# A change to a kernel

A Trainium2 kernel in Tile for eight cores. Each change is traced through the code before it is run; then its result is given, and at the end why.

## The inputs

From the reference program:

~~~python
D_MODEL = 1024
BATCH = 1
SEQ = 512
DEPTH = 2
N_A = DEPTH // 2
N_B = DEPTH - N_A
CONV_WIDTH = 31
N_HEADS = 8
HEAD_DIM = 64
V_DIM = 2 * HEAD_DIM
QK_WIDTH = 2 * N_HEADS * HEAD_DIM
V_WIDTH = N_HEADS * V_DIM
N_BUCKETS = 32
MAX_DISTANCE = 128
Q_BLOCK = 128
N_EXPERTS = 16
N_GROUPS = 4
EXPERTS_PER_GROUP = N_EXPERTS // N_GROUPS
TOP_K = 2
D_EXPERT = 512
ALPHA = (2.0 * DEPTH) ** 0.25
BETA = (8.0 * DEPTH) ** -0.25
LN_EPS = 1e-5
kernel_name = "yoco_conformer_diffattn_grouped_moe"
_drawn_inputs = setup_float32
def setup_float32(seed: int = 0) -> dict:
    key = jax.random.key(0)
    ks = jax.random.split(key, 32)
    nrm = jax.random.normal
    D, f32 = D_MODEL, jnp.float32
    w_kv_k = nrm(ks[9], (D, QK_WIDTH), f32) * D ** -0.5
    w_kv_v = nrm(ks[10], (D, V_WIDTH), f32) * D ** -0.5 * BETA
    return {
        "x": nrm(ks[0], (BATCH, SEQ, D), f32),
        "a_w_pw1": nrm(ks[1], (N_A, D, 2 * D), f32) * D ** -0.5,
        "a_b_pw1": 0.02 * nrm(ks[2], (N_A, 2 * D), f32),
        "a_w_dw": nrm(ks[3], (N_A, CONV_WIDTH, D), f32) * CONV_WIDTH ** -0.5,
        "a_b_dw": 0.02 * nrm(ks[4], (N_A, D), f32),
        "a_ln_g": 1.0 + 0.02 * nrm(ks[5], (N_A, D), f32),
        "a_ln_b": 0.02 * nrm(ks[6], (N_A, D), f32),
        "a_w_pw2": nrm(ks[7], (N_A, D, D), f32) * D ** -0.5 * BETA,
        "a_b_pw2": 0.02 * nrm(ks[8], (N_A, D), f32),
        "w_kv": jnp.concatenate([w_kv_k, w_kv_v], axis=1),
        "b_w_q": nrm(ks[11], (N_B, D, QK_WIDTH), f32) * D ** -0.5,
        "b_lambda": 0.1 * nrm(ks[12], (N_B, 4, HEAD_DIM), f32),
        "b_subln_g": 1.0 + 0.02 * nrm(ks[13], (N_B, V_DIM), f32),
        "b_w_o": nrm(ks[14], (N_B, V_WIDTH, D), f32) * V_WIDTH ** -0.5 * BETA,
        "rel_bias": 0.5 * nrm(ks[15], (N_BUCKETS, N_HEADS), f32),
        "ln_mix_g": 1.0 + 0.02 * nrm(ks[16], (DEPTH, D), f32),
        "ln_mix_b": 0.02 * nrm(ks[17], (DEPTH, D), f32),
        "ln_ffn_g": 1.0 + 0.02 * nrm(ks[18], (DEPTH, D), f32),
        "ln_ffn_b": 0.02 * nrm(ks[19], (DEPTH, D), f32),
        "router_w": nrm(ks[20], (D, N_EXPERTS), f32) * D ** -0.5,
        "router_bias": 0.01 * nrm(ks[21], (N_EXPERTS,), f32),
        "moe_w_gate": nrm(ks[22], (DEPTH, N_EXPERTS, D, D_EXPERT), f32) * D ** -0.5,
        "moe_w_up": nrm(ks[23], (DEPTH, N_EXPERTS, D, D_EXPERT), f32) * D ** -0.5,
        "moe_w_down": nrm(ks[24], (DEPTH, N_EXPERTS, D_EXPERT, D), f32) * D_EXPERT ** -0.5 * BETA,
    }
def setup_float32(seed=0):
    import zlib
    import numpy as np
    out = dict(_drawn_inputs(seed))
    spreads = {}
    factors = {'a_b_pw1': 3.638, 'b_subln_g': 4.482}
    for name, (base, spread) in spreads.items():
        noise = np.random.default_rng([zlib.crc32(name.encode()), seed]).standard_normal(out[name].shape)
        drawn = base * np.exp(spread * noise) if base else spread * noise
        out[name] = __import__('jax').numpy.asarray(drawn.astype(out[name].dtype))
    for name, factor in factors.items():
        out[name] = (out[name] * factor).astype(out[name].dtype)
    return out
def setup_inputs():
    return {k: jnp.asarray(v).astype(jnp.bfloat16) for k, v in setup_float32(0).items()}
~~~

## The kernel

This version passes the check below. Parts that the changes do not touch are left out, as marked.

~~~python
import math
import numpy as np
import ml_dtypes
from concourse import mybir
import concourse.bass as bass
BF = mybir.dt.bfloat16
F32 = mybir.dt.float32
I32 = mybir.dt.int32
ALU = mybir.AluOpType
ACTF = mybir.ActivationFunctionType
AX = mybir.AxisListType
ENG = mybir.EngineType
GROUPS = [list(range(8))]
EPS = 1e-5
ALPHA = 4.0 ** 0.25
LAM_INIT = 0.8 - 0.6 * math.exp(-0.3)
CW = 31
def input_shard_spec():
    c8 = ("core_a", "core_b", "hbm")
    return {
        "a_w_dw": (None, None, c8),
        "a_b_dw": (None, c8),
        "moe_w_gate": (None, c8, None, None),
        "moe_w_up": (None, c8, None, None),
        "moe_w_down": (None, c8, None, None),
    }
def _bucket(n):
    n = np.maximum(n, 0)
    nf = np.maximum(n, 1).astype(np.float32)
    large = 16 + (np.log(nf / np.float32(16)) / np.float32(math.log(8.0)) * np.float32(16)).astype(np.int32)
    large = np.minimum(large, 31)
    return np.where(n < 16, n, large)
def _consts():
    p = np.arange(128)
    ident = np.eye(128, dtype=np.float32)
    flip = ident[:, ::-1].copy()
    iota = np.tile(p[None, :], (128, 1)).astype(np.float32)
# ... lines 38 to 52 left out
    cb = np.concatenate([ident, id2, flip, iota, tri, oh], axis=1).astype(ml_dtypes.bfloat16)
# ... lines 54 to 57 left out
    cf = np.concatenate([ident, mp, np.tile(ntie, (128, 1))], axis=1).astype(np.float32)
    return cb, cf
def kernel(tc, ins, outs):
    nc = tc.nc
    PE, DVE, ACT, POOL, SP = nc.tensor, nc.vector, nc.scalar, nc.gpsimd, nc.sync
    cb_np, cf_np = _consts()
    cb_d = nc.inline_tensor(cb_np, name="const_bf")
    cf_d = nc.inline_tensor(cf_np, name="const_f32")
    rv_d = nc.dram_tensor("rvec_scratch", [1, 384], BF)
    with tc.sbuf_pool(name="w", bufs=1) as wp, tc.sbuf_pool(name="a", bufs=1) as ap, \
            tc.sbuf_pool(name="t", bufs=2) as tp, tc.psum_pool(name="ps", bufs=7) as pp, tc.psum_pool(name="pj", bufs=1) as pj, \
            tc.manual_schedule(engines={ENG.PE, ENG.Activation, ENG.DVE, ENG.SP}):
        def bank(dt=F32):
            return pp.tile([128, 512 if dt == F32 else 1024], dt, tag="ps", name="ps")
        def coll(*parts, **kw):
            with tc.collective(replica_groups=GROUPS, shared_outs=[o for o, _ in parts], sems=len(parts)) as cc:
                incs = [cc.remote_dma_broadcast_einops(o, i, remote_sem=recv, **kw) for recv, (o, i) in zip(cc.sems, parts)]
                for recv, inc, (o, _) in zip(cc.sems, incs, parts):
                    cc.wait_inc(recv, inc, acquire=[o])
        def after(dma, ins):
            tc.add_manual_dep(dma.ins, ins.ins.name, mybir.DependencyInfo(mybir.DependencyClass.Sync, mybir.DependencyReason.DATA),
                              reason="bulk load stays behind the exchange")
        def rsqrt(out, v, n):
            va = tp.tile([128, n], F32, name="rq_a")
            vb = tp.tile([128, n], F32, name="rq_b")
            t = tp.tile([128, n], F32, name="rq_t")
            DVE.tensor_scalar(out.bitcast(I32), v.bitcast(I32), -0.5, float(0x5F1FFFF9), ALU.mult, ALU.add)
            DVE.tensor_scalar(va[:], v, -0.703952253, None, ALU.mult)
            DVE.tensor_scalar(vb[:], v, -0.5, None, ALU.mult)
            for w, c in ((va, 0.703952253 * 2.38924456), (vb, 1.5)):
                if n == 1:
                    DVE.scalar_tensor_tensor(t[:], out, w[:], out, ALU.mult, ALU.mult)
                else:
                    DVE.tensor_tensor(t[:], out, out, ALU.mult)
                    DVE.tensor_tensor(t[:], t[:], w[:], ALU.mult)
                DVE.scalar_tensor_tensor(out, t[:], c, out, ALU.add, ALU.mult)
        cb = wp.tile([128, 960], BF, name="cb")
        cf = wp.tile([128, 272], F32, name="cf")
        ident, id2 = cb[:, 0:128], cb[:, 128:192]
        flip, iota, tri = (cb[:, 192 + i * 128:320 + i * 128] for i in range(3))
        oh = cb[0:32, 576:960]
        identf = cf[:, 0:128]
        mpair = cf[:, 128:256]
        ntie = cf[:, 256:272]
        rows = wp.tile([64, 128], BF, name="rows")
        rows2 = wp.tile([48, 128], BF, name="rows2")
        wpa = wp.tile([128, 8, 128], BF, tag="wq", name="wpa")
        wpg = wp.tile([128, 8, 128], BF, tag="wk", name="wpg")
        xT = wp.tile([128, 8, 512], BF, tag="x8", name="xT")
        NR = 32 + 2 + 1
        for hf in range(2):
            SP.dma_start_transpose(out=xT[:, :, hf * 256:(hf + 1) * 256], in_=ins["x"][0, hf * 256:(hf + 1) * 256, :])
        ACT.dma_start(out=cb[:, 0:192], in_=cb_d[:, 0:192])
        pida = ACT.partition_id()
        w1 = ins["a_w_pw1"][0, :, :].rearrange("(k p) c -> p k c", p=128)
        ACT.dma_start(out=wpg[:], in_=w1[:, :, bass.ds(pida * 128 + 1024, 128)])
        DVE.memset(rows[0:32, :], 0.0)
        ACT.dma_start(out=rows[32:34, :], in_=ins["a_b_pw1"][0, :].rearrange("(j c) -> j c", j=2)[:, bass.ds(pida * 128, 128)])
        ACT.dma_start(out=rows[0:31, :], in_=ins["a_w_dw"][0, :, :])
        ACT.dma_start(out=rows[34:35, :], in_=ins["a_b_dw"][:, :])
        ACT.dma_start(out=wpa[:], in_=w1[:, :, bass.ds(pida * 128, 128)])
        ACT.dma_start(out=cb[:, 192:960], in_=cb_d[:, 192:960])
        actw = wp.tile([128, 1], F32, name="actw")
        DVE.memset(actw[:], 0.0)
        ACT.activation(actw[:], actw[:], ACTF.Tanh)
        pid = SP.partition_id()
        SP.dma_start(out=cf[:], in_=cf_d[:, :])
        xh = wp.tile([128, 512], BF, name="xh")
        for h in range(2):
            SP.dma_start(out=xh[h * 64:(h + 1) * 64, :], in_=ins["x"][0, bass.ds(pid * 64, 64), h * 512:(h + 1) * 512])
        def bvec(src, name):
            t = wp.tile([128, 512], BF, name=name)
            for h in range(2):
                SP.dma_start(out=t[h * 64:(h + 1) * 64, :], in_=src[h * 512:(h + 1) * 512].unsqueeze(0).broadcast_to((64, 512)))
            return t
        for i, nm in enumerate(("ln_mix_g", "ln_mix_b")):
            SP.dma_start(out=rows2[i * 16:(i + 1) * 16, :], in_=ins[nm][:, :].rearrange("l (k p) -> (l k) p", k=8))
        for i, nm in enumerate(("a_ln_g", "a_ln_b")):
            SP.dma_start(out=rows2[32 + i * 8:40 + i * 8, :], in_=ins[nm][0, :].rearrange("(k p) -> k p", k=8))
        wrb = wp.tile([128, 8, 16], BF, name="wrb")
        SP.dma_start(out=wrb[:], in_=ins["router_w"][:, :].rearrange("(k p) e -> p k e", p=128))
        rbb = wp.tile([64, 16], BF, name="rbb")
        SP.dma_start(out=rbb[:], in_=ins["router_bias"][:].unsqueeze(0).broadcast_to((64, 16)))
        wp2 = wp.tile([128, 8, 1024], BF, tag="wbig", name="wp2")
        w2v = ins["a_w_pw2"][0, :, :].rearrange("(k p) c -> p k c", p=128)
        for q in range(2):
            SP.dma_start(out=wp2[:, q * 4:(q + 1) * 4, :], in_=w2v[:, q * 4:(q + 1) * 4, :])
        bp2 = bvec(ins["a_b_pw2"][0, :], "bp2")
        lnw = {}
        def lnvec(nm, l):
            lnw[nm, l] = (bvec(ins[nm + "_g"][l, :], f"{nm}g{l}"), bvec(ins[nm + "_b"][l, :], f"{nm}b{l}"))
        lnvec("ln_mix", 0)
        relb = wp.tile([32, 1], BF, name="relb")
        SP.dma_start(out=relb[:], in_=ins["rel_bias"][:, bass.ds(pid, 1)])
        lamt = wp.tile([128, 4, 64], BF, name="lamt")
        SP.dma_start(out=lamt[:].rearrange("p a b -> p (a b)"), in_=ins["b_lambda"][0, :, :].rearrange("a b -> (a b)").unsqueeze(0).broadcast_to((128, 256)))
        sgb = wp.tile([128, 128], BF, name="sgb")
        SP.dma_start(out=sgb[:], in_=ins["b_subln_g"][0, :].unsqueeze(0).broadcast_to((128, 128)))
        mw = {}
        def moe_load(l, e, which, dep=None):
            for nm in which:
                key = {"g": "moe_w_gate", "u": "moe_w_up", "d": "moe_w_down"}[nm]
                t = wp.tile([128, 4, 1024] if nm == "d" else [128, 8, 512], BF, tag=f"w{nm}{e}", name=f"w{nm}")
                mw[l, e, nm] = t
                for q in range(2):
                    n = t.shape[1] // 2
                    d = SP.dma_start(out=t[:, q * n:(q + 1) * n, :],
                                     in_=ins[key][l, e, :, :].rearrange("(k p) c -> p k c", p=128)[:, q * n:(q + 1) * n, :])
                    if dep is not None:
                        after(d, dep)
        onesm = wp.tile([128, 128], BF, name="onesm")
        DVE.memset(onesm[:], 1.0 / 1024.0)
        ones1 = wp.tile([64, 128], BF, name="ones1")
        DVE.memset(ones1[:], 1.0)
        c8t = wp.tile([64, 128], BF, name="c8t")
        DVE.memset(c8t[:], 8.0)
        onesf = wp.tile([128, 64], F32, name="onesf")
        POOL.memset(onesf[:], 1.0)
        junk = wp.tile([128, 512], BF, name="junk")
        POOL.memset(junk[:], 0.0)
        jps = pj.tile([128, 512], F32, name="jps")
        def warm(n):
            for _ in range(n):
                PE.matmul(jps[:], junk[:, 0:128], junk[:], start=True, stop=True)
        warm(9)
        cv = wp.tile([128, NR], F32, name="cv")
        hb = wp.tile([128, 33], F32, name="hb")
        dg = ap.tile([128, 2, 16, 64], BF, tag="Pm", name="dg")
        ba, bdw = cv[:, 32:33], cv[:, 34:35]
        def channel_vectors():
            psr = bank(BF)
            PE.transpose(psr[:, 0:NR], rows[0:NR, :], ident[0:NR, 0:NR])
            for h in range(2):
                PE.transpose(psr[h * 64:(h + 1) * 64, 64:96], rows[0:32, (1 - h) * 64:(2 - h) * 64], ident[0:32, 0:32])
            DVE.tensor_scalar(hb[:, 32:33], psr[:, 33:34], 0.5, None, ALU.mult)
            DVE.tensor_copy(cv[:], psr[:, 0:NR])
            for g in range(2):
                me, ot = slice(g * 64, g * 64 + 64), slice(64 - g * 64, 128 - g * 64)
                DVE.tensor_scalar(hb[me, g * 16:(g + 1) * 16], psr[me, 0:32:2], 0.5, None, ALU.mult)
                DVE.tensor_scalar(hb[ot, g * 16:(g + 1) * 16], psr[ot, 65:96:2], 0.5, None, ALU.mult)
            for g, eng in ((0, DVE), (1, POOL)):
                eng.tensor_tensor(dg[:, g], id2.unsqueeze(1).broadcast_to((128, 16, 64)),
                                  hb[:, g * 16:(g + 1) * 16].unsqueeze(2).broadcast_to((128, 16, 64)), ALU.mult)
        G = [wp.tile([128, 32 + 512], BF, name=f"G{g}") for g in range(2)]
        for g in range(2):
            POOL.memset(G[g][:, 0:32], 0.0)
        channel_vectors()
        for hf in range(2):
            ts = slice(hf * 256, (hf + 1) * 256)
            pg = bank()
            pa = bank()
            for k in range(8):
                PE.matmul(pg[:, 0:256], wpg[:, k, :], xT[:, k, ts], start=k == 0, stop=k == 7)
            for k in range(8):
                pw1_last = PE.matmul(pa[:, 0:256], wpa[:, k, :], xT[:, k, ts], start=k == 0, stop=k == 7)
            th = tp.tile([128, 256], F32, name="th")
            ACT.activation(th[:], pg[:, 0:256], ACTF.Tanh, bias=hb[:, 32:33], scale=0.5)
            aa = tp.tile([128, 256], F32, name="aa")
            ACT.activation(aa[:], pa[:, 0:256], ACTF.Identity, bias=ba)
            for g in range(2):
                me, ot = slice(g * 64, g * 64 + 64), slice(64 - g * 64, 128 - g * 64)
                o = 32 + hf * 256
                DVE.scalar_tensor_tensor(G[g][me, o:o + 256], th[me, :], 1.0, aa[me, :], ALU.add, ALU.mult)
                (POOL.tensor_copy if g else DVE.tensor_copy)(G[g][ot, o - 1:o + 255], G[g][me, o:o + 256])
        hc = ap.tile([128, 512], BF, name="hc")
        for hf in range(2):
            pc = bank()
            for m in range(16):
                for g in range(2):
                    o = 2 + 2 * m + hf * 256
                    rs = slice(g * 64, g * 64 + 64) if m == 15 else slice(0, 128)
                    PE.matmul(pc[g * 64:(g + 1) * 64, 0:256], dg[rs, g, m, :], G[g][rs, o:o + 256], start=m == 0, stop=m == 15,
                              skip_group_check=True)
            ACT.activation(hc[:, hf * 256:(hf + 1) * 256], pc[:, 0:256], ACTF.Identity, bias=bdw)
        wrf = wp.tile([128, 8, 16], F32, name="wrf")
        POOL.tensor_copy(wrf[:], wrb[:])
        prw = bank(BF)
        PE.transpose(prw[:, 0:48], rows2[:], ident[0:48, 0:48])
        gbc = wp.tile([128, 48], F32, name="gbc")
        DVE.tensor_copy(gbc[:], prw[:, 0:48])
        gw = wp.tile([128, 4, 8, 16], F32, name="gw")
        gws = wp.tile([128, 64], F32, name="gws")
        uc = wp.tile([64, 64], F32, name="uc")
        def router_gain():
            for i in range(4):
                POOL.tensor_tensor(gw[:, i], wrf[:], gbc[:, i * 8:(i + 1) * 8].unsqueeze(2).broadcast_to((128, 8, 16)), ALU.mult)
            DVE.tensor_reduce(gws[:].rearrange("p (i e) -> p i e", i=4), gw[:].rearrange("p i k e -> p i e k"), AX.X, ALU.add)
        def router_rows():
            puc = bank()
            PE.matmul(puc[0:64, 0:64], onesf[:], gws[:], start=True, stop=True)
            DVE.tensor_copy(uc[:], puc[0:64, 0:64])
        res1 = ap.tile([128, 512], F32, tag="res1", name="res1")
        DVE.scalar_tensor_tensor(res1[:], xh[:], ALPHA, bp2[:], ALU.mult, ALU.add)
        hr = ap.tile([128, 8, 64], BF, name="hr")
        coll((hr[:], hc[:].rearrange("p (s f) -> p s f", s=8)), rearrange="R p S f -> S p R f")
        hsq = ap.tile([128, 8, 64], BF, name="hsq")
# ... lines 254 to 259 left out
        for k in range(8):
            PE.matmul(pst[:, 64:128], onesm[:], hsq[:, k, :], start=k == 0, stop=k == 7)
        warm(11)
        msq = ap.tile([128, 64], F32, name="msq")
        ACT.activation(msq[:], pst[:, 0:64], ACTF.Square)
        mv = ap.tile([128, 64], F32, name="mvc")
        DVE.tensor_copy(mv[:], pst[:, 0:64])
        z = ap.tile([128, 8, 64], F32, tag="x3", name="z")
        for q in range(2):
            ks = slice(q * 4, (q + 1) * 4)
            POOL.tensor_tensor(z[:, ks, :], hr[:, ks, :], mv[:].unsqueeze(1).broadcast_to((128, 4, 64)), ALU.subtract)
            zi = POOL.tensor_tensor(z[:, ks, :], z[:, ks, :], gbc[:, 32 + q * 4:36 + q * 4].unsqueeze(2).broadcast_to((128, 4, 64)), ALU.mult)
        nv = ap.tile([128, 64], F32, name="nvc")
        DVE.scalar_tensor_tensor(nv[:], pst[:, 64:128], EPS, msq[:], ALU.add, ALU.subtract)
        rsd = ap.tile([128, 64], F32, name="rsd")
        rsqrt(rsd[:], nv[:], 64)
        zt = ap.tile([128, 8, 64], F32, tag="x2", name="zt")
        hn = ap.tile([128, 8, 64], BF, name="hn")
# ... lines 278 to 287 left out
        def proj_h(src, w):
            ps = bank()
            for k in range(8):
                for h in range(2):
                    PE.matmul(ps[h * 64:(h + 1) * 64, :], src[:, k, :], w[:, k, h * 512:(h + 1) * 512], start=k == 0, stop=k == 7)
            return ps
        def ln_h(ps, psc, resid, rsc, gb, name, router=None, heat=0):
            y = tp.tile([128, 512], F32, name="y")
            st = tp.tile([128, 4], F32, name="st")
            sq = tp.tile([128, 512], BF, name="sq")
# ... lines 298 to 307 left out
            if router is not None:
# ... lines 309 to 311 left out
                xtf = ap.tile([128, 4, 128], F32, tag="res1", name="xtf")
# ... lines 313 to 316 left out
            t = tp.tile([128, 512], F32, name="lt")
            nm = tp.tile([128, 1], F32, name="lnm")
            ms = tp.tile([128, 1], F32, name="lms")
            var = tp.tile([128, 1], F32, name="var")
            rs = tp.tile([128, 1], F32, name="rs")
# ... lines 322 to 334 left out
            if router is not None:
# ... lines 336 to 340 left out
                nl = tp.tile([64, 16], F32, name="nl")
                DVE.scalar_tensor_tensor(nl[:], uc[:, router * 16:(router + 1) * 16], nm[0:64, :], pl[0:64, 0:16], ALU.mult, ALU.add)
                DVE.scalar_tensor_tensor(nl[:], nl[:], rs[0:64, :], uc[:, (router + 2) * 16:(router + 3) * 16], ALU.mult, ALU.add)
            xb = ap.tile([128, 512], BF, tag="xb", name="xb")
            for c in range(2):
                DVE.scalar_tensor_tensor(xb[:, c * 256:(c + 1) * 256], t[:, c * 256:(c + 1) * 256], rs[:], gb[1][:, c * 256:(c + 1) * 256], ALU.mult, ALU.add)
            def fp32():
                x = ap.tile([128, 512], F32, tag=name, name=name)
                DVE.scalar_tensor_tensor(x[:], t[:], rs[:], gb[1][:], ALU.mult, ALU.add)
                return x
            return xb, fp32, nl
        def late_loads(dep):
            wqv = ins["b_w_q"][0, :, :].rearrange("(k p) c -> p k c", p=128)
            wkv = ins["w_kv"][:, :].rearrange("(k p) c -> p k c", p=128)
            L["wo"] = wp.tile([128, 8, 1024], BF, tag="wbig", name="wo")
            for n in ("wq", "wk", "wv"):
                L[n] = wp.tile([128, 8, 128], BF, tag=n, name=n)
            L["lnf0"] = lnvec("ln_ffn", 0)
            for s in range(2):
                after(SP.dma_start(out=L["wq"][:, :, s * 64:(s + 1) * 64], in_=wqv[:, :, bass.ds(pid * 64 + s * 512, 64)]), dep)
                after(SP.dma_start(out=L["wk"][:, :, s * 64:(s + 1) * 64], in_=wkv[:, :, bass.ds(pid * 64 + s * 512, 64)]), dep)
            after(SP.dma_start(out=L["wv"][:], in_=wkv[:, :, bass.ds(pid * 128 + 1024, 128)]), dep)
            for q in range(2):
                after(SP.dma_start(out=L["wo"][:, q * 4:(q + 1) * 4, :],
                                   in_=ins["b_w_o"][0, :, :].rearrange("(k p) c -> p k c", p=128)[:, q * 4:(q + 1) * 4, :]), dep)
            lnvec("ln_mix", 1)
            lnvec("ln_ffn", 1)
        L = {}
        A = {}
        def attn_prep():
            prv = bank()
            PE.matmul(prv[0:1, 0:384], relb[:], oh, start=True, stop=True)
            rvec = wp.tile([1, 384], BF, name="rvec")
            DVE.tensor_copy(rvec[:], prv[0:1, 0:384])
            DVE.memset(rvec[:, 256:384], -30000.0)
            SP.dma_start(out=rv_d[:, :], in_=rvec[:])
            bt = [wp.tile([128, 128], BF, name=f"bt{i}") for i in range(2)]
            for i in range(2):
                src = bass.AP(tensor=rv_d, offset=128 * (1 - i), ap=[[1, 128], [1, 128]])
                SP.dma_start(out=bt[i][:], in_=src)
            sel2 = wp.tile([2, 2, 128], BF, name="sel2")
            for s in range(2):
                DVE.tensor_copy(sel2[:, s, :], ident[0:2, s:s + 1].broadcast_to((2, 128)))
            lp = wp.tile([128, 2, 64], F32, name="lp")
            l4 = lamt[:].rearrange("p (a b) f -> p a b f", b=2)
            DVE.tensor_tensor(lp[:], l4[:, :, 0, :], l4[:, :, 1, :], ALU.mult)
            ls = wp.tile([128, 2], F32, name="ls")
            DVE.tensor_reduce(ls[:], lp[:], AX.X, ALU.add)
            ACT.activation(ls[:], ls[:], ACTF.Exp)
            lam = wp.tile([128, 1], F32, name="lam")
            DVE.tensor_tensor(lam[:], ls[:, 0:1], ls[:, 1:2], ALU.subtract)
            DVE.tensor_scalar(lam[:], lam[:], LAM_INIT, None, ALU.add)
            sg = wp.tile([128, 128], F32, name="sg")
            DVE.tensor_scalar(sg[:], sgb[:], 1.0 - LAM_INIT, None, ALU.mult)
            A.update(bt=bt, sel2=sel2, lam=lam, sg=sg)
        def moe(xb, fp32, nl, l):
            xg = wp.tile([128, 8, 512], BF, tag="x8", name="xg")
            coll((xg[:], xb[:]), repeat="R p f -> S p R f")
            ex = tp.tile([64, 16], F32, name="ex")
            ACT.activation(ex[:], nl[:], ACTF.Exp, scale=-1.0)
            DVE.tensor_scalar(ex[:], ex[:], 1.0, None, ALU.add)
            aff = tp.tile([64, 16], F32, name="aff")
            DVE.reciprocal(aff[:], ex[:])
            sel = tp.tile([64, 16], F32, name="sel")
            DVE.tensor_tensor(sel[:], aff[:], rbb[:], ALU.add)
            s4 = sel[:].rearrange("p (g e) -> p g e", g=4)
            dd = tp.tile([64, 4, 4, 4], F32, name="dd")
            DVE.tensor_tensor(dd[:], s4.unsqueeze(2).broadcast_to((64, 4, 4, 4)), s4.unsqueeze(3).broadcast_to((64, 4, 4, 4)), ALU.subtract)
            nt = ntie[0:64, :].rearrange("p (e j) -> p e j", e=4)
            DVE.tensor_tensor(dd[:], dd[:], nt.unsqueeze(1).broadcast_to((64, 4, 4, 4)), ALU.is_gt)
            rank = tp.tile([64, 16], F32, name="rank")
            DVE.tensor_reduce(rank[:].rearrange("p (g e) -> p g e", g=4), dd[:], AX.X, ALU.add)
            s2 = tp.tile([64, 16], F32, name="s2")
            DVE.scalar_tensor_tensor(s2[:], rank[:], 1.5, sel[:], ALU.is_lt, ALU.mult)
            gsc = tp.tile([64, 4], F32, name="gsc")
            DVE.tensor_reduce(gsc[:], s2[:].rearrange("p (g e) -> p g e", g=4), AX.X, ALU.add)
            gd = tp.tile([64, 4, 4], F32, name="gd")
            DVE.tensor_tensor(gd[:], gsc[:].unsqueeze(1).broadcast_to((64, 4, 4)), gsc[:].unsqueeze(2).broadcast_to((64, 4, 4)), ALU.subtract)
            DVE.tensor_tensor(gd[:], gd[:], nt, ALU.is_gt)
            gr = tp.tile([64, 4], F32, name="gr")
            DVE.tensor_reduce(gr[:], gd[:], AX.X, ALU.add)
            afs = tp.tile([64, 16], F32, name="afs")
            DVE.scalar_tensor_tensor(afs[:], rank[:], 1.5, aff[:], ALU.is_lt, ALU.mult)
            g0 = tp.tile([64, 16], F32, name="g0")
            gs = tp.tile([64, 1], F32, name="gs")
            DVE.scalar_tensor_tensor(g0[:].rearrange("p (g e) -> p g e", g=4), gr[:].unsqueeze(2).broadcast_to((64, 4, 4)), 0.5,
                                     afs[:].rearrange("p (g e) -> p g e", g=4), ALU.is_lt, ALU.mult, accum_out=gs[:])
            DVE.reciprocal(gs[:], gs[:])
            gsnd = ap.tile([64, 8, 2], F32, name=f"gsnd{l}")
            DVE.tensor_scalar(gsnd[:].rearrange("p s e -> p (s e)"), g0[:], gs[:], None, ALU.mult)
            grcv = ap.tile([64, 8, 2], F32, name=f"grcv{l}")
            coll((grcv[:], gsnd[:]), rearrange="R p S f -> S p R f")
            x = fp32()
            mk = ap.tile([64, 8, 2], BF, tag="mk", name="mk")
# ... lines 435 to 444 left out
            pos = ap.tile([128, 16], F32, tag="pos", name="pos")
            DVE.tensor_copy(pos[:], ppos[:, 0:16])
            ghl = ap.tile([64, 8, 2, 2], BF, tag="ghl", name="ghl")
# ... lines 448 to 450 left out
            cm = ap.tile([128, 1], F32, tag="cm", name="cm")
            ci = ap.tile([1, 1], I32, name=f"ci{l}")
            dsn = [ap.tile([128, 8, 256], BF, tag=f"dsn{c}", name="dsn") for c in range(2)]
            def one_pass(q):
                pq = pos
                if q:
                    pq = tp.tile([128, 16], F32, name="posq")
                    DVE.tensor_scalar(pq[:], pos[:], -128.0 * q, None, ALU.add)
                Pm = ap.tile([128, 8, 2, 128], BF, tag="Pm", name="Pm")
# ... lines 460 to 478 left out
                xgt = ap.tile([128, 8, 256], BF, tag="xgt", name="xgt")
# ... lines 480 to 485 left out
                for e in range(2):
# ... lines 487 to 495 left out
                    t1 = tp.tile([128, 512], F32, name="t1")
                    ACT.activation(t1[:], pg[:], ACTF.Tanh, scale=0.5)
                    DVE.scalar_tensor_tensor(t1[:], t1[:], 1.0, pg[:], ALU.add, ALU.mult)
                    h_ = ap.tile([128, 4, 128], BF, tag=f"hm{e}", name=f"hm{e}")
# ... lines 500 to 511 left out
                gsl0 = tp.tile([128, 4], F32, name="gsl0")
                DVE.tensor_copy(gsl0[:], pgs[:, 0:4])
                gsl = ap.tile([128, 2], F32, tag="gsl", name="gsl")
                DVE.tensor_tensor(gsl[:], gsl0[:, 0:4:2], gsl0[:, 1:4:2], ALU.add)
                DVE.tensor_scalar(gsl[:], gsl[:], 0.5, None, ALU.mult)
                PT = ap.tile([128, 2, 8, 64], BF, tag="PT", name="PT")
# ... lines 518 to 521 left out
                for e in range(2):
                    wd = mw[l, e, "d"]
                    y_ = ap.tile([128, 1024], BF, tag=f"ym{e}", name=f"ym{e}")
# ... lines 525 to 535 left out
                for c in range(2):
                    for s2_ in range(4):
                        pc = bank()
                        for s in range(2):
                            S = s2_ * 2 + s
# ... lines 541 to 552 left out
            def tail_onehot(base):
                pq = tp.tile([128, 16], F32, name="posq")
                DVE.tensor_scalar(pq[:], pos[:], -float(base), None, ALU.add)
                Pm = ap.tile([128, 8, 2, 64], BF, tag="Pm2", name="Pm2")
                for r in range(0, 8, 4):
                    DVE.tensor_tensor(Pm[:, r:r + 4].rearrange("p r e s -> p (r e) s"), iota[:, 0:64].unsqueeze(1).broadcast_to((128, 8, 64)),
                                      pq[:, 2 * r:2 * r + 8].unsqueeze(2).broadcast_to((128, 8, 64)), ALU.is_equal)
                return Pm
            def tail_gather(Pm):
# ... lines 562 to 568 left out
                xgt = ap.tile([128, 8, 128], BF, tag="xgt2", name="xgt2")
# ... lines 570 to 573 left out
            def tail_hidden(xgt):
                pg, pu = bank(), bank()
                for w, p in (("g", pg), ("u", pu)):
                    for k in range(8):
                        for e in range(2):
                            PE.matmul(p[e * 64:(e + 1) * 64, :], xgt[:, k, e * 64:(e + 1) * 64], mw[l, e, w][:, k, :], start=k == 0, stop=k == 7)
                t1 = tp.tile([128, 512], F32, name="t1")
                ACT.activation(t1[:], pg[:], ACTF.Tanh, scale=0.5)
                DVE.scalar_tensor_tensor(t1[:], t1[:], 1.0, pg[:], ALU.add, ALU.mult)
                hm = ap.tile([128, 512], BF, tag="hmt", name="hm2")
                DVE.tensor_tensor(hm[:], t1[:], pu[:], ALU.mult)
                return hm
            def tail_slots(Pm):
# ... lines 587 to 593 left out
                gsl = ap.tile([128, 2], F32, tag="gsl2", name="gsl2")
# ... lines 595 to 597 left out
                PT = ap.tile([128, 8, 64], BF, tag="PT2", name="PT2")
                DVE.tensor_copy(PT[:].rearrange("p r t -> p (r t)"), ppt[:, 0:512])
                return gsl, PT
            def tail_turn(hm):
                pht = bank(BF)
                for dt in range(4):
                    PE.transpose(pht[:, dt * 128:(dt + 1) * 128], hm[:, dt * 128:(dt + 1) * 128], ident)
                hT = ap.tile([128, 4, 128], BF, tag="hT", name="hT")
                ACT.copy(hT[:].rearrange("p a b -> p (a b)"), pht[:, 0:512])
                return hT
            def tail_down(hT, gsl):
                y_ = ap.tile([128, 1024], BF, tag="ymt", name="y2")
# ... lines 610 to 639 left out
            def beyond_192():
                with tc.If(rv > 192):
                    tail_pass(192)
                    with tc.If(rv > 256):
                        one_pass(2)
                        one_pass(3)
# ... lines 646 to 652 left out
            rc = [ap.tile([128, 8, 256], BF, tag=f"rc{c}", name="rc") for c in range(2)]
# ... lines 654 to 660 left out
        x2b, x2f, _ = ln_h(pm0, None, x1, ALPHA, lnw["ln_ffn", 0], "x2", heat=6)
        p2t = [bank(BF) for _ in range(2)]
        xa = []
        x2t = ap.tile([128, 2, 256], BF, name="x2t")
        for c in range(2):
# ... lines 666 to 668 left out
            xa.append(wp.tile([128, 8, 2, 2, 64], BF, tag=f"xa{c}", name="xa"))
        warm(9)
        coll(*[(xa[c][:].rearrange("p r j h t -> p r (j h t)"), x2t[:, c, :]) for c in range(2)], repeat="R p f -> S p R f")
        x2 = x2f()
        pq, pk, pv = bank(), bank(), bank()
        def v_part(c, jj):
            for j, h in ((jj, 0), (jj, 1)):
                k = h * 4 + c * 2 + j
                for tt in range(4):
                    for th_ in range(2):
                        PE.matmul(pv[th_ * 64:(th_ + 1) * 64, tt * 128:(tt + 1) * 128], xa[c][:, 2 * tt + th_, j, h, :], L["wv"][:, k, :],
                                  start=c + j + h + tt == 0, stop=c * j * h == 1, skip_group_check=True)
        for c in range(2):
            for w, p in ((L["wq"], pq), (L["wk"], pk)):
# ... lines 683 to 692 left out
        qT = ap.tile([128, 512], BF, name="qT")
        kT = ap.tile([128, 512], BF, name="kT")
        vv = ap.tile([128, 4, 130], BF, name="vv")
        POOL.memset(vv[:, :, 128:130], 1.0)
        ACT.mul(qT[:], pq[:], 0.125)
        DVE.tensor_copy(kT[:], pk[:])
        bt, sel2, lam, sg = A["bt"], A["sel2"], A["lam"], A["sg"]
        hd = [slice(0, 64), slice(64, 128)]
        blk = [slice(i * 128, (i + 1) * 128) for i in range(4)]
        nmx = ap.tile([128, 8], F32, name="nmx")
        o_ = ap.tile([128, 4, 128], F32, name="o_")
        ssq = ap.tile([128, 4], F32, name="ssq")
        order = (3, 2, 1, 0)
        def scores(i):
            n = (i + 1) * 128
            pss = [bank() for _ in range(2)]
            for s in range(2):
                PE.matmul(pss[s][:, 0:n], qT[hd[s], blk[i]], kT[hd[s], 0:n], start=True, stop=False, skip_group_check=True)
            for s in range(2):
                PE.matmul(pss[s][:, blk[i]], flip, bt[0][:], start=False, stop=i == 0, skip_group_check=True)
                if i:
                    PE.matmul(pss[s][:, blk[i - 1]], flip, bt[1][:], start=False, stop=True, skip_group_check=True)
            for s in range(2):
                DVE.tensor_reduce(nmx[:, 2 * i + s:2 * i + s + 1], pss[s][:, 0:n], AX.X, ALU.max, negate=True)
        def probs(i):
            n = (i + 1) * 128
            pst_ = [bank() for _ in range(2)]
            for j in range(i + 1):
                for s in range(2):
                    PE.matmul(pst_[s][:, blk[j]], kT[hd[s], blk[j]], qT[hd[s], blk[i]], start=j == 0, stop=False, skip_group_check=True)
            for s in range(2):
                PE.matmul(pst_[s][:, blk[i]], bt[0][:], flip, start=False, stop=False, skip_group_check=True)
                if i:
                    PE.matmul(pst_[s][:, blk[i - 1]], bt[1][:], flip, start=False, stop=False, skip_group_check=True)
            return pst_
        def exps(i, pst_):
            n = (i + 1) * 128
            pm = bank()
            PE.transpose(pm[0:2, 0:128], nmx[:, 2 * i:2 * i + 2], identf)
            nmT = tp.tile([2, 128], BF, name="nmT")
            ACT.copy(nmT[:], pm[0:2, 0:128])
            et = []
            for s in range(2):
                PE.matmul(pst_[s][:, 0:n], sel2[:, s, :], nmT[:].unsqueeze(1).broadcast_to((2, i + 1, 128)), start=False, stop=True, skip_group_check=True)
                e_ = tp.tile([128, 512], BF, name=f"e{s}")
                ACT.activation(e_[:, 0:n], pst_[s][:, 0:n], ACTF.Exp)
                et.append(e_)
            return et
        def values(i, et):
            po = bank()
            for s in range(2):
                for j in range(i + 1):
                    PE.matmul(po[:, s * 256:s * 256 + 130], et[s][:, blk[j]], vv[:, j, :], start=j == 0, stop=j == i, skip_group_check=True)
            rr = tp.tile([128, 2], F32, name="rr")
            DVE.reciprocal(rr[:], po[:, 128:512:256])
            DVE.tensor_tensor(rr[:, 1:2], rr[:, 1:2], lam[:], ALU.mult)
            t2 = tp.tile([128, 128], F32, name="at2")
            DVE.tensor_scalar(t2[:], po[:, 256:384], rr[:, 1:2], None, ALU.mult)
            DVE.scalar_tensor_tensor(o_[:, i, :], po[:, 0:128], rr[:, 0:1], t2[:], ALU.mult, ALU.subtract)
            sq = tp.tile([128, 128], BF, name="osq")
            if i:
                ACT.activation(sq[:], o_[:, i, :], ACTF.Square, accum_out=ssq[:, i:i + 1])
            else:
                DVE.scalar_tensor_tensor(sq[:], o_[:, i, :], 1.0, o_[:, i, :], ALU.mult, ALU.mult, accum_out=ssq[:, i:i + 1])
        pf = bank(BF)
        ofT = ap.tile([128, 512], BF, name="ofT")
        def norm(lo, hi):
            n = hi - lo
            vs = tp.tile([128, 4], F32, name="ovs")
            DVE.tensor_scalar(vs[:, 0:n], ssq[:, lo:hi], 1.0 / 128.0, EPS, ALU.mult, ALU.add)
            rsv = tp.tile([128, 4], F32, name="orsv")
            rsqrt(rsv[:, 0:n], vs[:, 0:n], n)
            for i in range(lo, hi):
                of = tp.tile([128, 128], BF, name="of")
                DVE.scalar_tensor_tensor(of[:], o_[:, i, :], rsv[:, i - lo:i - lo + 1], sg[:], ALU.mult, ALU.mult)
                PE.transpose(pf[:, blk[i]], of[:], ident)
                if i % 2:
                    (ACT.copy if i == 1 else DVE.tensor_copy)(ofT[:, (i - 1) * 128:(i + 1) * 128], pf[:, (i - 1) * 128:(i + 1) * 128])
        scores(3)
        scores(2)
        v_part(1, 1)
        ACT.copy(vv[:, :, 0:128], pv[:].rearrange("p (a b) -> p a b", a=4))
        t3 = probs(3)
        e3 = exps(3, t3)
        scores(1)
        t2_ = probs(2)
        e2 = exps(2, t2_)
        scores(0)
        t1_ = probs(1)
        values(3, e3)
        e1 = exps(1, t1_)
        t0_ = probs(0)
        values(2, e2)
        e0 = exps(0, t0_)
        values(1, e1)
        values(0, e0)
        warm(9)
        norm(0, 4)
        warm(5)
        oT = ap.tile([128, 8, 64], BF, name="oT")
        coll((oT[:], ofT[:].rearrange("p (s f) -> p s f", s=8)), rearrange="R p S f -> S p R f")
        pm1, x3, _ = moe(*ln_h(proj_h(oT, L["wo"]), None, x2, ALPHA, lnw["ln_mix", 1], "x3", router=1), 1)
        x4, _, _ = ln_h(pm1, None, x3, ALPHA, lnw["ln_ffn", 1], "x4")
        xo = [ap.tile([128, 8, 256], BF, tag=f"rc{c}", name="xo") for c in range(2)]
        coll(*[(xo[c][:], x4[:, c * 256:(c + 1) * 256]) for c in range(2)], repeat="R p f -> S p R f")
        for c in range(2):
            for h in range(2):
                (ACT if h else SP).dma_start(out=outs[0][0, :, h * 512 + c * 256:h * 512 + (c + 1) * 256].rearrange("(r t) f -> t r f", r=8),
                             in_=xo[c][h * 64:(h + 1) * 64, :, :])
~~~

## The check

Each version is built for the chip and then run in the instruction-level simulator with its race detector on. The run must end, and the outputs must be finite and agree with the reference within bounds. A version can fail by a data race, a semaphore race, a deadlock, NaN or inf, wrong values, a read of memory that it has not written, or a refusal by the build. The simulator fills memory that was never written with NaN and refuses most reads of bytes that still belong to an earlier tile. Tile gives a tile its slot at its first write; tiles of one tag take their slots in the order in which the code first writes them, while other ready work may be reordered; a deadlock over slots is found when the kernel is built. The race detector takes semaphore waits and drains, with what follows from them, as order. Queue order serves between TensorE's matmuls and transposes, except in the row-tile case below; on another engine it does not order a compute instruction's write after an earlier compute instruction's read, whatever the distance. It also counts as data races, when nothing orders them, two engines on one PSUM bank and 32-partition quadrant, reads included; two matmuls from different row tiles of one tiling mode into one bank and quadrant; and two Pool instructions in which different Q7 cores both read or both write the same 16 partitions, the cores being counted from each operand's start partition. A wait on an engine's compute instruction covers its earlier compute instructions. Most reads of SBUF or PSUM bytes last written under another tensor's name are refused, padding included.

## Change 1, to the kernel above

~~~diff
--- before.py
+++ after.py
@@ -100,26 +100,28 @@
         mpair = cf[:, 128:256]
         ntie = cf[:, 256:272]
         rows = wp.tile([64, 128], BF, name="rows")
-        rows2 = wp.tile([48, 128], BF, name="rows2")
+        rows2 = wp.tile([49, 128], BF, name="rows2")
+        junk = wp.tile([128, 512], BF, name="junk")
         wpa = wp.tile([128, 8, 128], BF, tag="wq", name="wpa")
         wpg = wp.tile([128, 8, 128], BF, tag="wk", name="wpg")
         xT = wp.tile([128, 8, 512], BF, tag="x8", name="xT")
         NR = 32 + 2 + 1
         for hf in range(2):
             SP.dma_start_transpose(out=xT[:, :, hf * 256:(hf + 1) * 256], in_=ins["x"][0, hf * 256:(hf + 1) * 256, :])
-        ACT.dma_start(out=cb[:, 0:192], in_=cb_d[:, 0:192])
         pida = ACT.partition_id()
         w1 = ins["a_w_pw1"][0, :, :].rearrange("(k p) c -> p k c", p=128)
+        DVE.memset(junk[:], 0.0)
+        DVE.memset(rows[0:32, :], 0.0)
         ACT.dma_start(out=wpg[:], in_=w1[:, :, bass.ds(pida * 128 + 1024, 128)])
-        DVE.memset(rows[0:32, :], 0.0)
+        POOL.dma_start(out=cb[:, 0:192], in_=cb_d[:, 0:192])
+        POOL.dma_start(out=rows[0:31, :], in_=ins["a_w_dw"][0, :, :])
+        POOL.dma_start(out=rows[34:35, :], in_=ins["a_b_dw"][:, :])
         ACT.dma_start(out=rows[32:34, :], in_=ins["a_b_pw1"][0, :].rearrange("(j c) -> j c", j=2)[:, bass.ds(pida * 128, 128)])
-        ACT.dma_start(out=rows[0:31, :], in_=ins["a_w_dw"][0, :, :])
-        ACT.dma_start(out=rows[34:35, :], in_=ins["a_b_dw"][:, :])
         ACT.dma_start(out=wpa[:], in_=w1[:, :, bass.ds(pida * 128, 128)])
-        ACT.dma_start(out=cb[:, 192:960], in_=cb_d[:, 192:960])
         actw = wp.tile([128, 1], F32, name="actw")
         DVE.memset(actw[:], 0.0)
         ACT.activation(actw[:], actw[:], ACTF.Tanh)
+        ACT.dma_start(out=cb[:, 192:960], in_=cb_d[:, 192:960])
         pid = SP.partition_id()
         SP.dma_start(out=cf[:], in_=cf_d[:, :])
         xh = wp.tile([128, 512], BF, name="xh")
@@ -134,6 +136,7 @@
             SP.dma_start(out=rows2[i * 16:(i + 1) * 16, :], in_=ins[nm][:, :].rearrange("l (k p) -> (l k) p", k=8))
         for i, nm in enumerate(("a_ln_g", "a_ln_b")):
             SP.dma_start(out=rows2[32 + i * 8:40 + i * 8, :], in_=ins[nm][0, :].rearrange("(k p) -> k p", k=8))
+        SP.dma_start(out=rows2[48:49, :], in_=ins["b_subln_g"][:, :])
         wrb = wp.tile([128, 8, 16], BF, name="wrb")
         SP.dma_start(out=wrb[:], in_=ins["router_w"][:, :].rearrange("(k p) e -> p k e", p=128))
         rbb = wp.tile([64, 16], BF, name="rbb")
@@ -151,8 +154,6 @@
         SP.dma_start(out=relb[:], in_=ins["rel_bias"][:, bass.ds(pid, 1)])
         lamt = wp.tile([128, 4, 64], BF, name="lamt")
         SP.dma_start(out=lamt[:].rearrange("p a b -> p (a b)"), in_=ins["b_lambda"][0, :, :].rearrange("a b -> (a b)").unsqueeze(0).broadcast_to((128, 256)))
-        sgb = wp.tile([128, 128], BF, name="sgb")
-        SP.dma_start(out=sgb[:], in_=ins["b_subln_g"][0, :].unsqueeze(0).broadcast_to((128, 128)))
         mw = {}
         def moe_load(l, e, which, dep=None):
             for nm in which:
@@ -173,13 +174,11 @@
         DVE.memset(c8t[:], 8.0)
         onesf = wp.tile([128, 64], F32, name="onesf")
         POOL.memset(onesf[:], 1.0)
-        junk = wp.tile([128, 512], BF, name="junk")
-        POOL.memset(junk[:], 0.0)
         jps = pj.tile([128, 512], F32, name="jps")
         def warm(n):
             for _ in range(n):
                 PE.matmul(jps[:], junk[:, 0:128], junk[:], start=True, stop=True)
-        warm(9)
+        warm(11)
         cv = wp.tile([128, NR], F32, name="cv")
         hb = wp.tile([128, 33], F32, name="hb")
         dg = ap.tile([128, 2, 16, 64], BF, tag="Pm", name="dg")
@@ -201,15 +200,18 @@
         G = [wp.tile([128, 32 + 512], BF, name=f"G{g}") for g in range(2)]
         for g in range(2):
             POOL.memset(G[g][:, 0:32], 0.0)
+        def pw1(hf, w):
+            p = bank()
+            for k in range(8):
+                PE.matmul(p[:, 0:256], w[:, k, :], xT[:, k, hf * 256:(hf + 1) * 256], start=k == 0, stop=k == 7)
+            return p
+        pgs_ = [pw1(0, wpg)]
         channel_vectors()
+        pas_ = [pw1(0, wpa)]
+        pgs_.append(pw1(1, wpg))
+        pas_.append(pw1(1, wpa))
         for hf in range(2):
-            ts = slice(hf * 256, (hf + 1) * 256)
-            pg = bank()
-            pa = bank()
-            for k in range(8):
-                PE.matmul(pg[:, 0:256], wpg[:, k, :], xT[:, k, ts], start=k == 0, stop=k == 7)
-            for k in range(8):
-                pw1_last = PE.matmul(pa[:, 0:256], wpa[:, k, :], xT[:, k, ts], start=k == 0, stop=k == 7)
+            pg, pa = pgs_[hf], pas_[hf]
             th = tp.tile([128, 256], F32, name="th")
             ACT.activation(th[:], pg[:, 0:256], ACTF.Tanh, bias=hb[:, 32:33], scale=0.5)
             aa = tp.tile([128, 256], F32, name="aa")
@@ -232,9 +234,9 @@
         wrf = wp.tile([128, 8, 16], F32, name="wrf")
         POOL.tensor_copy(wrf[:], wrb[:])
         prw = bank(BF)
-        PE.transpose(prw[:, 0:48], rows2[:], ident[0:48, 0:48])
-        gbc = wp.tile([128, 48], F32, name="gbc")
-        DVE.tensor_copy(gbc[:], prw[:, 0:48])
+        PE.transpose(prw[:, 0:49], rows2[:], ident[0:49, 0:49])
+        gbc = wp.tile([128, 49], F32, name="gbc")
+        DVE.tensor_copy(gbc[:], prw[:, 0:49])
         gw = wp.tile([128, 4, 8, 16], F32, name="gw")
         gws = wp.tile([128, 64], F32, name="gws")
         uc = wp.tile([64, 64], F32, name="uc")
@@ -390,8 +392,8 @@
             lam = wp.tile([128, 1], F32, name="lam")
             DVE.tensor_tensor(lam[:], ls[:, 0:1], ls[:, 1:2], ALU.subtract)
             DVE.tensor_scalar(lam[:], lam[:], LAM_INIT, None, ALU.add)
-            sg = wp.tile([128, 128], F32, name="sg")
-            DVE.tensor_scalar(sg[:], sgb[:], 1.0 - LAM_INIT, None, ALU.mult)
+            sg = wp.tile([128, 1], F32, name="sg")
+            DVE.tensor_scalar(sg[:], gbc[:, 48:49], 1.0 - LAM_INIT, None, ALU.mult)
             A.update(bt=bt, sel2=sel2, lam=lam, sg=sg)
         def moe(xb, fp32, nl, l):
             xg = wp.tile([128, 8, 512], BF, tag="x8", name="xg")
@@ -702,41 +704,50 @@
         nmx = ap.tile([128, 8], F32, name="nmx")
         o_ = ap.tile([128, 4, 128], F32, name="o_")
         ssq = ap.tile([128, 4], F32, name="ssq")
-        order = (3, 2, 1, 0)
+        def pair(i):
+            n = (i + 1) * 128
+            if i > 1:
+                return [bank()[:, 0:n] for _ in range(2)]
+            b = bank()
+            return [b[:, s * n:(s + 1) * n] for s in range(2)]
         def scores(i):
             n = (i + 1) * 128
-            pss = [bank() for _ in range(2)]
+            pss = pair(i)
             for s in range(2):
-                PE.matmul(pss[s][:, 0:n], qT[hd[s], blk[i]], kT[hd[s], 0:n], start=True, stop=False, skip_group_check=True)
+                PE.matmul(pss[s], qT[hd[s], blk[i]], kT[hd[s], 0:n], start=i > 1 or s == 0, stop=False, skip_group_check=True)
             for s in range(2):
                 PE.matmul(pss[s][:, blk[i]], flip, bt[0][:], start=False, stop=i == 0, skip_group_check=True)
                 if i:
                     PE.matmul(pss[s][:, blk[i - 1]], flip, bt[1][:], start=False, stop=True, skip_group_check=True)
             for s in range(2):
-                DVE.tensor_reduce(nmx[:, 2 * i + s:2 * i + s + 1], pss[s][:, 0:n], AX.X, ALU.max, negate=True)
+                DVE.tensor_reduce(nmx[:, 2 * i + s:2 * i + s + 1], pss[s], AX.X, ALU.max, negate=True)
         def probs(i):
-            n = (i + 1) * 128
-            pst_ = [bank() for _ in range(2)]
+            pst_ = pair(i)
             for j in range(i + 1):
                 for s in range(2):
-                    PE.matmul(pst_[s][:, blk[j]], kT[hd[s], blk[j]], qT[hd[s], blk[i]], start=j == 0, stop=False, skip_group_check=True)
+                    PE.matmul(pst_[s][:, blk[j]], kT[hd[s], blk[j]], qT[hd[s], blk[i]], start=j == 0 and (i > 1 or s == 0), stop=False, skip_group_check=True)
             for s in range(2):
                 PE.matmul(pst_[s][:, blk[i]], bt[0][:], flip, start=False, stop=False, skip_group_check=True)
                 if i:
                     PE.matmul(pst_[s][:, blk[i - 1]], bt[1][:], flip, start=False, stop=False, skip_group_check=True)
             return pst_
-        def exps(i, pst_):
+        def turn_max(i):
+            PE.transpose(jps[0:2, blk[i]], nmx[:, 2 * i:2 * i + 2], identf)
+            nmT = tp.tile([2, 128], BF, name="nmT")
+            ACT.copy(nmT[:], jps[0:2, blk[i]])
+            return nmT
+        def exps(i, pst_, nmT):
             n = (i + 1) * 128
-            pm = bank()
-            PE.transpose(pm[0:2, 0:128], nmx[:, 2 * i:2 * i + 2], identf)
-            nmT = tp.tile([2, 128], BF, name="nmT")
-            ACT.copy(nmT[:], pm[0:2, 0:128])
             et = []
+            if i < 2:
+                e_ = tp.tile([128, 512], BF, name=f"e{1 - i}")
             for s in range(2):
-                PE.matmul(pst_[s][:, 0:n], sel2[:, s, :], nmT[:].unsqueeze(1).broadcast_to((2, i + 1, 128)), start=False, stop=True, skip_group_check=True)
-                e_ = tp.tile([128, 512], BF, name=f"e{s}")
-                ACT.activation(e_[:, 0:n], pst_[s][:, 0:n], ACTF.Exp)
-                et.append(e_)
+                PE.matmul(pst_[s], sel2[:, s, :], nmT[:].unsqueeze(1).broadcast_to((2, i + 1, 128)), start=False, stop=True, skip_group_check=True)
+                if i > 1:
+                    e_ = tp.tile([128, 512], BF, name=f"e{s}")
+                t_ = e_[:, 0:n] if i > 1 else e_[:, s * n:(s + 1) * n]
+                ACT.activation(t_, pst_[s], ACTF.Exp)
+                et.append(t_)
             return et
         def values(i, et):
             po = bank()
@@ -764,26 +775,37 @@
             rsqrt(rsv[:, 0:n], vs[:, 0:n], n)
             for i in range(lo, hi):
                 of = tp.tile([128, 128], BF, name="of")
-                DVE.scalar_tensor_tensor(of[:], o_[:, i, :], rsv[:, i - lo:i - lo + 1], sg[:], ALU.mult, ALU.mult)
+                if i % 2:
+                    ACT.activation(of[:], o_[:, i, :], ACTF.Copy, scale=rsv[:, i - lo:i - lo + 1])
+                else:
+                    DVE.tensor_scalar(of[:], o_[:, i, :], rsv[:, i - lo:i - lo + 1], None, ALU.mult)
                 PE.transpose(pf[:, blk[i]], of[:], ident)
                 if i % 2:
-                    (ACT.copy if i == 1 else DVE.tensor_copy)(ofT[:, (i - 1) * 128:(i + 1) * 128], pf[:, (i - 1) * 128:(i + 1) * 128])
+                    cs = slice((i - 1) * 128, (i + 1) * 128)
+                    if i == 1:
+                        ACT.activation(ofT[:, cs], pf[:, cs], ACTF.Copy, scale=sg[:])
+                    else:
+                        DVE.tensor_scalar(ofT[:, cs], pf[:, cs], sg[:], None, ALU.mult)
         scores(3)
         scores(2)
         v_part(1, 1)
         ACT.copy(vv[:, :, 0:128], pv[:].rearrange("p (a b) -> p a b", a=4))
-        t3 = probs(3)
-        e3 = exps(3, t3)
         scores(1)
-        t2_ = probs(2)
-        e2 = exps(2, t2_)
         scores(0)
-        t1_ = probs(1)
+        st3 = probs(3)
+        st2 = probs(2)
+        m3 = turn_max(3)
+        e3 = exps(3, st3, m3)
+        m2 = turn_max(2)
+        st1 = probs(1)
+        e2 = exps(2, st2, m2)
+        m1 = turn_max(1)
         values(3, e3)
-        e1 = exps(1, t1_)
-        t0_ = probs(0)
+        e1 = exps(1, st1, m1)
+        st0 = probs(0)
+        m0 = turn_max(0)
+        e0 = exps(0, st0, m0)
         values(2, e2)
-        e0 = exps(0, t0_)
         values(1, e1)
         values(0, e0)
         warm(9)
~~~

### Trace

1. The diff, hunk by hunk:
- Loads: `rows2` grows to 49 partitions. `junk` is declared earlier and cleared on DVE. The `cb[:, 0:192]`, `rows[0:31]` and `rows[34:35]` loads move from ACT to POOL. The load of `cb[:, 192:960]` moves after the Tanh warm-up.
- `rows2[48:49]` takes `b_subln_g`; `sgb` goes.
- `warm(9)` becomes `warm(11)`.
- `pw1(hf, w)` issues the four pw1 groups, with `channel_vectors()` after the first; `pw1_last` is gone.
- The `prw` transpose and `gbc` have 49 columns. `sg` becomes `[128, 1]`.
- `pair(i)` gives two banks for i of 2 or 3, but one bank split in halves for i of 0 or 1. `scores`, `probs` and `exps` use it.
- `turn_max` puts the max transpose into `jps`. For i < 2, both halves of `exps` go into one tile.
- `norm` applies `sg` after the transpose. The attention call order changes; `order` goes.

2. Early loads. `DVE.memset(rows[0:32, :], 0.0)` is written before `POOL.dma_start(out=rows[0:31, :], ...)`, so Tile sees a write after write and puts a semaphore between them. Rows 32:34 still come from ACT and row 34 from POOL. All three precede the transpose of `rows[0:NR]`, with NR = 35. The transfers are plain copies, which GpSimd may issue. `junk` is cleared before `warm` reads it. The early use of `cb` needs columns 0:192 only, and Tile tracks the DMA that writes them.

3. `rows2`. `ins["b_subln_g"][:, :]` is `[1, 128]` and fills partition 48, so all 49 rows are written. Could the odd count damage the transpose? The Trainium skill says a 2-byte PE transpose writes pairs of slots and zeroes the half-word after an odd last element. That is column 49 of `prw`, and `DVE.tensor_copy(gbc[:], prw[:, 0:49])` does not read it. Columns 0:48 keep their meaning, and column 48 holds gain f on partition f.

4. pw1 banks. First writes are in the order pgs_[0], psr, pas_[0], pgs_[1], pas_[1]: five of the seven slots. Two `pc` tiles bring the count to seven. `prw` then needs a freed slot, and the Tanh of hf = 0 frees the first one without needing `prw`. `th` takes its bias from `hb`, written in `channel_vectors`, whose inputs do not depend on pw1. No cycle is seen here. No printed line uses `pw1_last` or `order`; a use in left-out lines cannot be excluded.

5. `sg` in `norm`. `of` is token by feature, and `pf` after the transpose is feature by token. So `scale=sg[:]` and `tensor_scalar(..., sg[:], ...)` with a `[128, 1]` operand apply gain f on partition f. The mathematics is unchanged. For ACT, the Trainium skill allows a per-partition pointer scale on an ACTIVATE.

6. `pair` by hand. For i = 3, n = 512: two banks. For i = 2, n = 384: two banks. For i = 1, n = 256: one bank, columns 0:256 and 256:512, which fills 2 KiB exactly. For i = 0, n = 128: columns 0:128 and 128:256.

7. Accumulate flags in a shared bank. `start=i > 1 or s == 0` gives a start at s = 0 only, for i = 1. That clears the bits of the bank in all four quadrants. The s = 1 matmul finds clear bits in columns 256:512 and overwrites, if it comes after. The idiom of one start per bank with disjoint columns is the one the Trainium skill states. As arithmetic in issue order, the values come out right.

8. Is issue order enough for that pair? The lines are `PE.matmul(pss[s], qT[hd[s], blk[i]], kT[hd[s], 0:n], ...)`, with `hd = [slice(0, 64), slice(64, 128)]`. At s = 0 both operands start at partition 0 with K = 64; at s = 1 they start at partition 64 with K = 64. These are row tiles 0 and 64 of one 64-row mode. M is 128, so both outputs cover all four quadrants.

9. In the old code `pss = [bank() for _ in range(2)]` put the two row tiles in different banks. In the new one, `scores(1)` issues s = 0 into columns 0:256 and s = 1 into columns 256:512 of the same bank, back to back. The Trainium skill's PSUM page warns that two TensorE writes from different row tiles of one tiling mode into one bank and quadrant collide, with software left to separate them. Disjoint columns do not help: the unit is bank and quadrant. Both are PE instructions, so Tile leaves them to queue order, which the check does not accept across row tiles. Nothing sits between them: the first `flip` matmul (K = 128) comes after both. The race is there on every schedule.

10. The same pattern recurs in `scores(0)`, `probs(1)` and `probs(0)`. In `probs(1)`, j = 0 and j = 1 alternate `kT[hd[s], blk[j]]` for s = 0 and 1 into one bank: four matmuls of alternating row tiles. The `sel2` matmuls have K = 2 at partition 0 for both s, so they share a row tile and add nothing.

11. The conv tap m = 15 also uses row tiles 0 and 64 in one `pc` bank, but g = 0 writes partitions 0:64 and g = 1 writes 64:128. Those are different quadrants, so it gives no argument that `scores(1)` is safe.

12. `turn_max` and slots. `jps[0:2, blk[i]]` is written by PE and read by ACT; Tile serialises two engines on a bank. `nmT` has two slots: m1 needs the slot of m3, whose readers in `exps(3)` are issued earlier. The third `e0` tile (i = 1) needs the readers in `values(3)`, also issued earlier; the same holds for `e1` at i = 0. Bank demand: pq, pk, pv and four score banks make seven. `scores(1)` and `scores(0)` take the slots of pq and pk, freed by the qT and kT copies, and `probs(3)` takes two of pv's slot and the four score slots, whose readers are all issued earlier. No slot cycle appears.

13. Weighing. Loads, gain, flags and slots hold on the printed lines. The fault is the halved bank of `pair(i)` for i of 1 and 0, met first in `scores(1)`, where two unordered row tiles write one bank and quadrant. The forecast is a data race reported by the detector, in PSUM, before any comparison of values.

Verdict before the run: it fails with a data race (chance of passing: 4 in 100).

### Result

The version failed with a data race.

~~~text
concourse.bass_interp.WorkerRaceCondition: Worker process crashed during simulation: 1 (exit code 1), 2 (exit code 1), 3 (exit code 1), 4 (exit code 1), 5 (exit code 1), 6 (exit code 1), 7 (exit code 1), 8 (exit code 1)
Worker 1 raised bass_rust.PsumBankConflict: PSUM bank conflict (core 0): PE WRITE(ps_2482) and the earlier PE WRITE(ps_2482) both use PSUM bank 3, partitions 0-31, and nothing orders them: the earlier instruction is PE instruction #1263 and engine PE is only synchronized with PE instructions through #1173. PSUM collision: two Tensor Engine matmuls from different row tiles (stationary operands at SBUF partitions 0 and 64, tiling mode 64x128) write the same PSUM bank quadrant (partitions 0-127 and 0-127) without ordering. The PE array runs different row tiles of one tiling mode concurrently; on  [cut]
Prior Instruction I-2483 :  PE Matmult out=[dt.float32@ps_2482_set:[[512, 128], [1, 256]]] in=[dt.bfloat16@kT_2435_set:[[512, 64], [1, 256]], dt.bfloat16@qT_2434_set+128:[[512, 64], [1, 128]]] start_tensor_calc=True stop_tensor_calc=False tile_size=(64, 128) tile_position=(0, 0) ldweights=False  layer=timed_kernel
Current Instruction I-2484 :  PE Matmult out=[dt.float32@ps_2482_set+256:[[512, 128], [1, 256]]] in=[dt.bfloat16@kT_2435_set+32768:[[512, 64], [1, 256]], dt.bfloat16@qT_2434_set+32896:[[512, 64], [1, 128]]] start_tensor_calc=False stop_tensor_calc=False tile_size=(64, 128) tile_position=(64, 0) ldweights=False  layer=timed_kernel
Prior Instruction Traceback:
File "kernel.py", line 793, in kernel
scores(1)
File "kernel.py", line 717, in scores
PE.matmul(pss[s], qT[hd[s], blk[i]], kT[hd[s], 0:n], start=i > 1 or s == 0, stop=False, skip_group_check=True)
~~~

## Trying a fix

Step 9 found this fault: I-2483 and I-2484 are the two matmuls of `scores(1)`, row tiles (0, 0) and (64, 0), writing columns 0 and 256 onward of `ps_2482`, bank 3. Each half needs its own bank and its own start, in `scores` and `probs` for i of 1 and 0.

~~~diff
--- before.py
+++ after.py
@@ -707,13 +707,10 @@
         def pair(i):
             n = (i + 1) * 128
-            if i > 1:
-                return [bank()[:, 0:n] for _ in range(2)]
-            b = bank()
-            return [b[:, s * n:(s + 1) * n] for s in range(2)]
+            return [bank()[:, 0:n] for _ in range(2)]
         def scores(i):
             n = (i + 1) * 128
             pss = pair(i)
             for s in range(2):
-                PE.matmul(pss[s], qT[hd[s], blk[i]], kT[hd[s], 0:n], start=i > 1 or s == 0, stop=False, skip_group_check=True)
+                PE.matmul(pss[s], qT[hd[s], blk[i]], kT[hd[s], 0:n], start=True, stop=False, skip_group_check=True)
             for s in range(2):
                 PE.matmul(pss[s][:, blk[i]], flip, bt[0][:], start=False, stop=i == 0, skip_group_check=True)
@@ -726,5 +723,5 @@
             for j in range(i + 1):
                 for s in range(2):
-                    PE.matmul(pst_[s][:, blk[j]], kT[hd[s], blk[j]], qT[hd[s], blk[i]], start=j == 0 and (i > 1 or s == 0), stop=False, skip_group_check=True)
+                    PE.matmul(pst_[s][:, blk[j]], kT[hd[s], blk[j]], qT[hd[s], blk[i]], start=j == 0, stop=False, skip_group_check=True)
             for s in range(2):
                 PE.matmul(pst_[s][:, blk[i]], bt[0][:], flip, start=False, stop=False, skip_group_check=True)
~~~

Each bank now receives one row tile, and its first matmul clears the bits. The new risk is bank demand. `scores(1)` reuses pq and pk, and `scores(0)`, `probs(3)`, `probs(2)` and `probs(1)` can reuse slots freed by the pv copy and the max reductions. `probs(0)` can follow `exps(3)`, so seven banks suffice without a cycle. A fault later in the kernel, hidden by this stop, is the remaining doubt. Chance of passing: 88 in 100.

The patched version passed the check.

The pass shows that the detector accepts the separate banks and that seven slots suffice, though not which tile takes which slot; the patched version was not run on a chip. The patch cures the fault and gives up the halved bank for rows 1 and 0, keeping the call order, `turn_max` and the shared `e_` tile. "Each half needs its own bank" is too strong, since a wait would also serve. "Each bank now receives one row tile" holds only for the K = 64 matmuls: `flip` has K = 128 and `sel2` K = 2.

## Why change 1 failed

Tile leaves two PE instructions that follow each other on one bank of one tile to queue order, which does not order different row tiles of one tiling mode; the rule on row tiles is on the PSUM page of the Trainium skill. Before the change, two banks per call protected these matmuls. A chip would be harmed too: that page measures such writes raising error 1004 at four or more fp32 columns per matmul. This kernel was not run on one.

The trace in hindsight. The forecast was right, and by the real cause. Steps 8 and 9 decided it. The further sites named in step 10, `scores(0)`, `probs(1)` and `probs(0)`, were not reached by the failing run; the patched version gives each of them two banks as well. Step 4 left uses in unprinted lines open; the build got past them.

To carry over. When a change puts two matmul outputs into one bank, list the tiling mode and the start partition of the stationary operand of every matmul into it. Matmuls from different row tiles of one tiling mode, such as K = 64 slices at partitions 0 and 64, need separate banks or quadrants, or a wait or an explicit drain between them, however disjoint their columns.
